# A change to a kernel

A Trainium2 kernel in Tile for eight cores. Each change is traced through the code before it is run; then its result is given, and at the end why.

## The inputs

From the reference program:

~~~python
D_MODEL = 1024
BATCH = 1
SEQ = 2048
DEPTH = 1
HEAD_DIM = 64
ATT_Q_HEADS = 6
ATT_KV_HEADS = 2
ATT_GROUP = ATT_Q_HEADS // ATT_KV_HEADS
RET_HEADS = 6
POOL_WIDTH = D_MODEL - (ATT_Q_HEADS + RET_HEADS) * HEAD_DIM
POOL_WINDOWS = (2, 4, 8, 16)
POOL_GROUPS = len(POOL_WINDOWS)
POOL_GROUP_WIDTH = POOL_WIDTH // POOL_GROUPS
WINDOW = 128
BLOCK = 128
RET_CHUNK = 128
N_BUCKETS = 32
MAX_DISTANCE = 128
D_FF = 4 * D_MODEL
RMS_EPS = 1e-6
ROPE_BASE = 10000.0
NEG_INF = -1e30
ATT_Q_W = ATT_Q_HEADS * HEAD_DIM
ATT_KV_W = ATT_KV_HEADS * HEAD_DIM
RET_W = RET_HEADS * HEAD_DIM
IN_SIZES = (ATT_Q_W, ATT_KV_W, ATT_KV_W, RET_W, RET_W, RET_W, RET_W, POOL_WIDTH)
IN_WIDTH = sum(IN_SIZES)
SPLIT_POINTS = tuple(int(v) for v in np.cumsum(IN_SIZES)[:-1])
MIX_WIDTH = ATT_Q_W + RET_W + POOL_WIDTH
kernel_name = "hybrid_swa_retention_pool_block"
_drawn_inputs = setup_float32
def setup_float32(seed: int = 0) -> dict:
    key = jax.random.key(0)
    ks = jax.random.split(key, 12)
    f32 = jnp.float32
    nrm = lambda k, s: jax.random.normal(k, s, dtype=f32)
    return {
        "x": nrm(ks[0], (BATCH, SEQ, D_MODEL)),
        "attn_norm_g": 1.0 + 0.1 * nrm(ks[1], (DEPTH, D_MODEL)),
        "w_in": nrm(ks[2], (DEPTH, D_MODEL, IN_WIDTH)) * D_MODEL ** -0.5,
        "attn_sinks": 0.5 * nrm(ks[3], (DEPTH, ATT_Q_HEADS)),
        "rel_bias": 0.5 * nrm(ks[4], (N_BUCKETS, ATT_Q_HEADS)),
        "pool_w": nrm(ks[5], (DEPTH, POOL_GROUPS, POOL_GROUP_WIDTH, POOL_GROUP_WIDTH)) * POOL_GROUP_WIDTH ** -0.5,
        "pool_scale": 1.0 + 0.1 * nrm(ks[6], (DEPTH, POOL_WIDTH)),
        "w_out": nrm(ks[7], (DEPTH, MIX_WIDTH, D_MODEL)) * MIX_WIDTH ** -0.5,
        "mlp_norm_g": 1.0 + 0.1 * nrm(ks[8], (DEPTH, D_MODEL)),
        "w_up": nrm(ks[9], (DEPTH, D_MODEL, D_FF)) * D_MODEL ** -0.5,
        "w_down": nrm(ks[10], (DEPTH, D_FF, D_MODEL)) * D_FF ** -0.5,
        "final_norm_g": 1.0 + 0.1 * nrm(ks[11], (D_MODEL,)),
    }
def setup_float32(seed=0):
    import zlib
    import numpy as np
    out = dict(_drawn_inputs(seed))
    spreads = {}
    factors = {'attn_sinks': 8.0}
    for name, (base, spread) in spreads.items():
        noise = np.random.default_rng([zlib.crc32(name.encode()), seed]).standard_normal(out[name].shape)
        drawn = base * np.exp(spread * noise) if base else spread * noise
        out[name] = __import__('jax').numpy.asarray(drawn.astype(out[name].dtype))
    for name, factor in factors.items():
        out[name] = (out[name] * factor).astype(out[name].dtype)
    return out
def setup_inputs():
    return {k: jnp.asarray(v).astype(jnp.bfloat16) for k, v in setup_float32(0).items()}
~~~

## The kernel

This version passes the check below.

~~~python
from contextlib import ExitStack
import ml_dtypes
import numpy as np
import concourse.bass as bass
from concourse.kernels.custom_comms.operand import DstId, remote_transfer
from concourse.libnrt import TRN2_NUM_CORES_PER_NODE, PhysicalAddress, get_dma_mask_from_physical, logical_to_physical_core_id
from concourse import mybir
from concourse.masks import make_identity
F32 = mybir.dt.float32
BF = mybir.dt.bfloat16
AF = mybir.ActivationFunctionType
ALU = mybir.AluOpType
AX = mybir.AxisListType
ET = mybir.EngineType
EPS = 1e-6
NEG = -8e30
GROUPS = [list(range(8))]
def _gather_routes(slot):
    phys = [logical_to_physical_core_id(lg, slot, trn_type="TRN2") for lg in range(TRN2_NUM_CORES_PER_NODE)]
    routes = {}
    for lg, ph in enumerate(phys):
        dst = phys[lg - lg % 8]
        routes[ph] = (lg % 8, dst, get_dma_mask_from_physical(ph, dst))
    total = {}
    for _, dst, mask in routes.values():
        total[dst] = total.get(dst, 0) + bin(mask).count("1")
    return {ph: r + (total[r[1]],) for ph, r in routes.items()}
def input_shard_spec():
    return {}
def _bf(a):
    return np.ascontiguousarray(np.asarray(a, np.float32).astype(ml_dtypes.bfloat16))
def _gammas():
    return 1.0 - 2.0 ** (-5.0 - np.arange(6, dtype=np.float64))
def _rot_table():
    inv = (1.0 / (np.float32(10000.0) ** np.linspace(0.0, 1.0, 32, dtype=np.float32))).astype(np.float32)
    ang = (np.arange(2048, dtype=np.float32)[:, None] * inv[None, :]).astype(np.float32).astype(np.float64)
    t = (np.arange(2048) % 256).astype(np.float64)[:, None] + 1.0
    g = _gammas()[None, :]
    dec = np.stack([0.125 * g ** (-t), g ** t], axis=1)
    trig = np.stack([np.cos(ang), np.sin(ang)], axis=1)
    tab = dec[:, :, None, :, None] * trig[:, None, :, None, :]
    return _bf(tab.reshape(2048, 768))
def _mask_table():
    j = np.arange(128)[:, None]
    i = np.arange(128)[None, :]
    return _bf(np.concatenate([(i >= j).astype(np.float32), np.eye(128)[::-1]], axis=1))
def _core_table():
    g = _gammas()
    tab = np.zeros((8, 128, 50), np.float64)
    for c in range(8):
        for p in range(3):
            for hh in range(2):
                d = g[2 * p + hh] ** (256.0 * (c - 4))
                tab[c, hh * 64:(hh + 1) * 64, p] = 1.0 / d
                tab[c, hh * 64:(hh + 1) * 64, 3 + p] = d
        tab[c, :, 6:6 + c] = 1.0
        for t, ws in enumerate(((2, 4), (8, 16))):
            for hh, w in enumerate(ws):
                n = np.arange(16) + 1.0
                cnt = np.minimum(n, w) if c == 0 else np.full(16, float(w))
                tab[c, hh * 64:(hh + 1) * 64, 14 + t * 16:30 + t * 16] = w / cnt
                tab[c, hh * 64:(hh + 1) * 64, 48 + t] = 1.0 / w
        tab[c, :, 46] = NEG if c == 0 else 0.0
        tab[c, :, 47] = 0.0 if c == 0 else 1.0
    return tab.reshape(1024, 50).astype(np.float32)
def _bucket_table():
    dist = 255 - np.arange(512)
    n = np.maximum(dist, 0)
    large = 16 + (np.log(np.maximum(n, 1) / 16) / np.log(128 / 16) * 16).astype(np.int64)
    b = np.where(n < 16, n, np.minimum(large, 31))
    tab = np.zeros((33, 512), np.float32)
    ok = (dist >= 0) & (dist < 128)
    tab[b[ok], np.arange(512)[ok]] = 8.0
    tab[32, ~ok] = NEG
    return _bf(tab)
def kernel(tc, ins, outs):
    nc = tc.nc
    v, s, g, pe, sy = nc.vector, nc.scalar, nc.gpsimd, nc.tensor, nc.sync
    x, out = ins["x"], outs[0]
    w_in, w_out, w_up, w_down = ins["w_in"], ins["w_out"], ins["w_up"], ins["w_down"]
    rot_d = nc.inline_tensor(_rot_table(), name="rot_tab")
    mask_d = nc.inline_tensor(_mask_table(), name="mask_tab")
    core_d = nc.inline_tensor(_core_table(), name="core_tab")
    buck_d = nc.inline_tensor(_bucket_table(), name="buck_tab")
    skew_d = nc.dram_tensor("skew", [6, 512], BF)
    with (
        tc.sbuf_pool(name="keep", bufs=1) as keep,
        tc.psum_pool(name="ps", bufs=8) as pp,
        tc.manual_schedule(engines={ET.PE, ET.DVE, ET.Activation, ET.Pool, ET.SP}),
    ):
        def bank(shape, dt=F32):
            return pp.tile(shape, dt, name="bk", tag="bk")
        x_sb = keep.tile([128, 2, 1024], BF, name="x_sb")
        yT = keep.tile([128, 8, 256], BF, name="yT")
        x1 = keep.tile([128, 2, 1024], F32, name="x1")
        def wchunk(k, n):
            return keep.tile([128, k, n], BF, name="wch", tag="wch", bufs=13, padded_shape=[128, 4096 // n, n] if 4096 % n == 0 else None)
        ident = keep.tile([128, 128], BF, name="ident")
        cols = keep.tile([128, 18], F32, name="cols")
        epsc = keep.tile([128, 1], F32, name="epsc")
        r2 = keep.tile([128, 2], F32, name="r2")
        with tc.sbuf_pool(name="early", bufs=1) as ep, tc.sbuf_pool(name="tmp", bufs=2) as tp:
            xp = ep.tile([128, 1024], BF, name="xp")
            xT = ep.tile([128, 8, 384], BF, name="xT")
            rows = ep.tile([18, 128], BF, name="rows")
            maskt = ep.tile([128, 256], BF, name="maskt")
            tri, flip = maskt[:, 0:128], maskt[:, 128:256]
            cot = ep.tile([128, 50], F32, name="cot")
            rot = ep.tile([128, 2, 2, 2, 192], BF, name="rot")
            brev = ep.tile([128, 2, 6, 256], BF, name="brev")
            sink = ep.tile([128, 6], BF, name="sink")
            nsink = ep.tile([128, 6], F32, name="nsink")
            pw = ep.tile([128, 2, 128], BF, name="pw")
            ones_b = ep.tile([128, 128], BF, name="ones_b")
            buck = ep.tile([33, 512], BF, name="buck")
            relb = ep.tile([33, 6], BF, name="relb")
            rvec = ep.tile([6, 512], BF, name="rvec")
            def load_in(eng, lo, hi, parts=1, between=()):
                tl = wchunk(8, hi - lo)
                kn = 8 // parts
                for c in range(parts):
                    if c:
                        between[c - 1]()
                    (eng if c == 0 else sy).dma_start(out=tl[:, c * kn:(c + 1) * kn, :], in_=w_in[0, c * kn * 128:(c + 1) * kn * 128, lo:hi].rearrange("(k p) n -> p k n", p=128))
                return tl
            def cols_of(tiles):
                def w(kt, a, b):
                    for lo, tl in tiles:
                        n = tl.shape[2]
                        if lo <= a and b <= lo + n:
                            return tl[:, kt, a - lo:b - lo]
                    raise AssertionError((a, b))
                return w
            zero = ep.tile([128, 512], BF, name="zero")
            v.memset(zero[:], 0.0)
            g.dma_start(out=relb[0:32, :], in_=ins["rel_bias"][:, :])
            g.memset(relb[32:33, :], 1.0)
            make_identity(nc, ident[:])
            regs = []
            def load_x():
                pid = sy.partition_id()
                tok0 = pid * 256
                tokp = (pid * 256 + 1920) % 2048
                regs.extend((pid, tok0, tokp))
                for b in range(2):
                    sy.dma_start(out=x_sb[:, b, :], in_=x[0, bass.ds(tok0 + b * 128, 128), :])
            def load_small():
                s.dma_start(out=buck[:], in_=buck_d[:, :])
                s.dma_start(out=rows[0:8, :], in_=ins["attn_norm_g"][0, :].rearrange("(k p) -> k p", p=128))
                s.preload_act_table_set("natural_log_exp_and_others")
                load_x()
            w0l = load_in(s, 0, 256, 2, (load_small,))
            pid, tok0, tokp = regs
            w0 = cols_of([(0, w0l), (256, load_in(sy, 256, 512))])
            v.memset(epsc[:], EPS)
            v.memset(ones_b[:], 1.0)
            sy.dma_start(out=xp[:], in_=x[0, bass.ds(tokp, 128), :])
            g.dma_start(out=maskt[:], in_=mask_d[:, :])
            g.dma_start(out=rows[8:16, :], in_=ins["mlp_norm_g"][0, :].rearrange("(k p) -> k p", p=128))
            g.dma_start(out=rows[16:18, :], in_=ins["pool_scale"][0, :].rearrange("(k p) -> k p", p=128))
            g.dma_start(out=sink[:], in_=ins["attn_sinks"][0, :].partition_broadcast(128))
            warm = bank([128, 512])
            def warm_up(n):
                for i in range(n):
                    pe.matmul(warm[:], lhsT=zero[:, 0:128], rhs=zero[:], start=True, stop=True)
            warm_up(6)
            pb = bank([6, 512])
            pe.matmul(pb[:], lhsT=relb[:], rhs=buck[:], start=True, stop=True)
            v.tensor_copy(out=rvec[:], in_=pb[:])
            sy.dma_start(out=cot[:], in_=core_d[bass.ds(pid * 128, 128), :])
            sy.dma_start(out=skew_d[:, :], in_=rvec[:])
            w2k = load_in(sy, 1024, 1408)
            sy.dma_start(out=brev[:, 1, :, :], in_=bass.AP(skew_d, 0, [[1, 128], [512, 6], [1, 256]]))
            sy.dma_start(out=rot[:].rearrange("p b k t n -> p b (k t n)"), in_=rot_d[bass.ds(tok0, 256), :].rearrange("(b p) n -> p b n", p=128))
            w2 = cols_of([(0, w2k), (384, load_in(sy, 1408, 1792))])
            w4 = cols_of([(0, load_in(sy, 2176, 2432))])
            w1 = cols_of([(0, load_in(sy, 512, 1024))])
            w3 = cols_of([(0, load_in(sy, 1792, 2176))])
            wot, wut, wdt = [], [], []
            def load_out(c):
                wot.append(wchunk(4, 1024))
                sy.dma_start(out=wot[c][:], in_=w_out[0, c * 512:(c + 1) * 512, :].rearrange("(k p) n -> p k n", p=128))
            def load_up(c):
                sy.dma_start(out=wut[c][:], in_=w_up[0, :, c * 512:(c + 1) * 512].rearrange("(k p) n -> p k n", p=128))
            def load_down(c):
                wdt.append(wchunk(4, 1024))
                sy.dma_start(out=wdt[c][:], in_=w_down[0, c * 512:(c + 1) * 512, :].rearrange("(k p) n -> p k n", p=128))
            load_out(0)
            pc = bank([128, 18], BF)
            pe.transpose(pc[:, 0:8], rows[0:8, :], ident[0:8, 0:8])
            v.tensor_copy(out=cols[:, 0:8], in_=pc[:, 0:8])
            def x_tile(b):
                return xp[:, :] if b == 0 else x_sb[:, b - 1, :]
            ssq = ep.tile([128, 3], F32, name="ssq")
            rinv = ep.tile([128, 3], F32, name="rinv")
            nrinv = ep.tile([128, 3], F32, name="nrinv")
            lnt = ep.tile([128, 3], F32, name="lnt")
            dg = ep.tile([128, 3, 2, 128], BF, name="dg")
            junk = tp.tile([128, 1024], BF, name="junk", tag="junk", bufs=1)
            junk1 = tp.tile([128, 1024], BF, name="junk1", tag="junk1", bufs=1)
            def row_scale(lo, hi):
                s.activation(out=lnt[:, lo:hi], in_=ssq[:, lo:hi], func=AF.Ln, scale=1.0 / 1024, bias=epsc[:])
                s.activation(out=rinv[:, lo:hi], in_=lnt[:, lo:hi], func=AF.Exp, scale=-0.5)
            def x_T(b, i):
                pt = bank([128, 4, 128], BF)
                for k in range(4):
                    pe.transpose(pt[:, k, :], x_tile(b)[:, (4 * i + k) * 128:(4 * i + k + 1) * 128], ident[:])
                return pt
            def x_T_out(b, i, pt, eng):
                if eng is v:
                    v.tensor_tensor(out=xT[:, 4 * i:4 * i + 4, b * 128:(b + 1) * 128], in0=pt[:],
                                    in1=cols[:, 4 * i:4 * i + 4].unsqueeze(2).to_broadcast([128, 4, 128]), op=ALU.mult)
                else:
                    for k in range(4):
                        kt = 4 * i + k
                        s.activation(out=xT[:, kt, b * 128:(b + 1) * 128], in_=pt[:, k, :], func=AF.Copy, scale=cols[:, kt:kt + 1])
            s.activation(out=junk[:], in_=x_tile(1), func=AF.Square, accum_out=ssq[:, 1:2])
            pts = {}
            for b in (1, 2):
                for i in range(2):
                    pts[b, i] = x_T(b, i)
            x_T_out(1, 0, pts[1, 0], v)
            x_T_out(1, 1, pts[1, 1], v)
            x_T_out(2, 0, pts[2, 0], s)
            x_T_out(2, 1, pts[2, 1], v)
            s.activation(out=junk[:], in_=x_tile(2), func=AF.Square, accum_out=ssq[:, 2:3])
            row_scale(1, 3)
            s.activation(out=junk[:], in_=x_tile(0), func=AF.Square, accum_out=ssq[:, 0:1])
            row_scale(0, 1)
            wdiag = ep.tile([128, 8, 128], BF, name="wdiag")
            g.memset(pw[:], 0.0)
            for t in range(2):
                for hh in range(2):
                    g.dma_start(out=pw[hh * 64:hh * 64 + 64, t, hh * 64:hh * 64 + 64], in_=ins["pool_w"][0, 2 * t + hh, :, :])
            g.tensor_tensor(out=wdiag[:], in0=ident[:].unsqueeze(1).to_broadcast([128, 8, 128]),
                            in1=cot[:, 6:14].unsqueeze(2).to_broadcast([128, 8, 128]), op=ALU.mult)
            pwA = ep.tile([128, 2, 128], BF, name="pwA")
            pwB = ep.tile([128, 2, 128], BF, name="pwB")
            rb = ep.tile([128, 384], F32, name="rb")
            kN = ep.tile([128, 384], BF, name="kN")
            kX = ep.tile([128, 384], BF, name="kX")
            qT = ep.tile([128, 3, 256], BF, name="qT")
            pq = [bank([128, 2, 256]), bank([128, 256])]
            def wmm(dst, w, lo, t0, t1=384):
                for kt in range(8):
                    pe.matmul(dst, lhsT=w(kt, lo, lo + 128), rhs=xT[:, kt, t0:t1], start=(kt == 0), stop=(kt == 7))
            prb = None
            def rb_diag(b):
                v.tensor_scalar(out=dg[:, b, 0, :], in0=ident[:], scalar1=rinv[:, b:b + 1], scalar2=None, op0=ALU.mult)
                v.scalar_tensor_tensor(out=dg[:, b, 1, :], in0=ident[:], scalar=rinv[:, b:b + 1], in1=dg[:, b, 0, :], op0=ALU.mult, op1=ALU.subtract)
            def rb_mm(b):
                for i in range(2):
                    pe.matmul(prb[:, b * 128:(b + 1) * 128], lhsT=ones_b[:], rhs=dg[:, b, i, :], start=(i == 0), stop=(i == 1))
            for b in (1, 2):
                rb_diag(b)
            for b in range(2):
                for j in range(2):
                    wmm(pq[0][:, j, b * 128:(b + 1) * 128], w0, j * 128, 128 + b * 128, 256 + b * 128)
            wmm(pq[1][:], w0, 256, 128)
            prb = bank([128, 384])
            for b in (1, 2):
                rb_mm(b)
            ppt = [x_T(0, i) for i in range(2)]
            s.copy(out=rb[:, 128:384], in_=prb[:, 128:384])
            x_T_out(0, 0, ppt[0], s)
            x_T_out(0, 1, ppt[1], v)
            v.tensor_tensor(out=qT[:, 0:2, :], in0=pq[0][:], in1=rb[:, 128:384].unsqueeze(1).to_broadcast([128, 2, 256]), op=ALU.mult)
            pka = bank([128, 384])
            wmm(pka[:, 128:384], w0, 384, 128)
            rb_diag(0)
            g.tensor_scalar(out=nrinv[:], in0=rinv[:], scalar1=-1.0, scalar2=None, op0=ALU.mult)
            v.tensor_tensor(out=kN[:, 128:384], in0=pka[:, 128:384], in1=rb[:, 128:384], op=ALU.mult)
            def tokmm(ps, b, w, lo, hi, kts=range(8)):
                for kt in kts:
                    pe.matmul(ps, lhsT=xT[:, kt, b * 128:(b + 1) * 128], rhs=w(kt, lo, hi), start=(kt == 0), stop=(kt == 7))
            pk = [None, None]
            pk[0] = bank([128, 384])
            tokmm(pk[0][:], 1, w2, 0, 384, range(4))
            wmm(pka[:, 0:128], w0, 384, 0, 128)
            rb_mm(0)
            s.copy(out=rb[:, 0:128], in_=prb[:, 0:128])
            v.tensor_tensor(out=qT[:, 2, :], in0=pq[1][:], in1=rb[:, 128:384], op=ALU.mult)
            v.tensor_tensor(out=kN[:, 0:128], in0=pka[:, 0:128], in1=rb[:, 0:128], op=ALU.mult)
            for kv in range(2):
                s.copy(out=kX[64 - kv * 64:128 - kv * 64, :], in_=kN[kv * 64:kv * 64 + 64, :])
            v.tensor_scalar(out=brev[:, 0, :, 0:128], in0=brev[:, 1, :, 0:128], scalar1=cot[:, 46:47], scalar2=None, op0=ALU.add)
            v.tensor_copy(out=brev[:, 0, :, 128:256], in_=brev[:, 1, :, 128:256])
            v.tensor_scalar(out=nsink[:], in0=sink[:], scalar1=-1.0, scalar2=None, op0=ALU.mult)
            units = [(hh, b, None) for b in (1, 0) for hh in range(2)] + [(hh, None, 2) for hh in range(2)]
            members = {u: ([(p, u[1]) for p in range(2)] if u[2] is None else [(2, b) for b in range(2)]) for u in units}
            sc = {}
            for i in range(0, 6, 2):
                for u in units[i:i + 2]:
                    hh, b, h2 = u
                    sc[u] = bank([128, 2, 256])
                    pe.matmul(sc[u][:], lhsT=flip, rhs=brev[:, b, hh:hh + 3:2, :] if h2 is None else brev[:, :, 4 + hh, :], start=True, stop=False)
                if i == 0:
                    tokmm(pk[0][:], 1, w2, 0, 384, range(4, 8))
                for m in range(2):
                    for u in units[i:i + 2]:
                        hh = u[0]
                        p, b = members[u][m]
                        lo = hh * 64
                        kk = kN if (2 * p + hh) // 3 == hh else kX
                        pe.matmul(sc[u][:, m, :], lhsT=qT[lo:lo + 64, p, b * 128:(b + 1) * 128],
                                  rhs=kk[lo:lo + 64, b * 128:b * 128 + 256], start=False, stop=(m == 1))
            mx = ep.tile([128, 2, 6], F32, name="mx")
            negm = ep.tile([128, 2, 6], F32, name="negm")
            den = ep.tile([128, 2, 6], F32, name="den")
            esk = ep.tile([128, 2, 6], F32, name="esk")
            def heads(tile_, u):
                hh, b, h2 = u
                return tile_[:, b, hh:hh + 3:2] if h2 is None else tile_[:, :, 4 + hh]
            prob = {}
            def softmax(u):
                hh, b, h2 = u
                nsk = nsink[:, hh:hh + 3:2] if h2 is None else nsink[:, 4 + hh:5 + hh].to_broadcast([128, 2])
                pr = ep.tile([128, 2, 256], BF, name=f"prob{units.index(u)}")
                v.tensor_reduce(out=heads(mx, u), in_=sc[u][:], axis=AX.X, op=ALU.max)
                v.scalar_tensor_tensor(out=heads(negm, u), in0=heads(mx, u), scalar=-0.125, in1=nsk, op0=ALU.mult, op1=ALU.min)
                for m in range(2):
                    p, bb = members[u][m]
                    h = 2 * p + hh
                    s.activation(out=pr[:, m, :], in_=sc[u][:, m, :], func=AF.Exp, scale=0.125, bias=negm[:, bb, h:h + 1], accum_out=den[:, bb, h:h + 1])
                prob[u] = pr
            vR = ep.tile([128, 2, 384], BF, name="vR")
            kR = ep.tile([128, 2, 384], BF, name="kR")
            qR = ep.tile([128, 2, 384], BF, name="qR")
            kRT = ep.tile([128, 3, 256], BF, name="kRT")
            qRT = ep.tile([128, 3, 256], BF, name="qRT")
            vA = ep.tile([128, 3, 128], BF, name="vA")
            def rotary(ps, b, which, dst):
                ta = tp.tile([128, 384], BF, name="rota", tag="rota")
                tb = tp.tile([128, 384], BF, name="rotb", tag="rotb")
                pv = ps.rearrange("p (a two) -> p a two", two=2)
                tav, tbv, dv = (t_.rearrange("p (a two) -> p a two", two=2) for t_ in (ta[:], tb[:], dst))
                cosv = rot[:, b, which, 0, :].unsqueeze(2).to_broadcast([128, 192, 2])
                v.scalar_tensor_tensor(out=tav, in0=pv, scalar=rinv[:, b + 1:b + 2], in1=cosv, op0=ALU.mult, op1=ALU.mult)
                for e in range(2):
                    v.scalar_tensor_tensor(out=tbv[:, :, e], in0=pv[:, :, 1 - e], scalar=rinv[:, b + 1:b + 2], in1=rot[:, b, which, 1, :], op0=ALU.mult, op1=ALU.mult)
                g.tensor_tensor(out=dv[:, :, 0], in0=tav[:, :, 0], in1=tbv[:, :, 0], op=ALU.subtract)
                g.tensor_tensor(out=dv[:, :, 1], in0=tav[:, :, 1], in1=tbv[:, :, 1], op=ALU.add)
            S_all = ep.tile([128, 8, 192], BF, name="S_all")
            coll = ExitStack()
            cc = coll.enter_context(tc.collective(replica_groups=GROUPS, shared_outs=[S_all[:]], sems=1))
            softmax(units[0])
            softmax(units[1])
            pk[1] = bank([128, 384])
            tokmm(pk[1][:], 2, w2, 0, 384)
            softmax(units[2])
            rotary(pk[0][:], 0, 0, kR[:, 0, :])
            softmax(units[3])
            rotary(pk[1][:], 1, 0, kR[:, 1, :])
            for b in range(2):
                pv_ = bank([128, 384])
                tokmm(pv_[:], b + 1, w2, 384, 768)
                softmax(units[4 + b])
                s.activation(out=vR[:, b, :], in_=pv_[:], func=AF.Copy, scale=rinv[:, b + 1:b + 2])
            u_ = ep.tile([128, 2, 272], BF, name="u_")
            s2 = ep.tile([128, 2, 272], F32, name="s2")
            s4 = ep.tile([128, 272], F32, name="s4")
            s8 = ep.tile([128, 272], F32, name="s8")
            win = ep.tile([128, 2, 256], BF, name="win")
            def vq(b):
                pvq = bank([128, 512])
                tokmm(pvq[:], b + 1, w1, 0, 512)
                s.activation(out=vA[:, b + 1, :], in_=pvq[:, 0:128], func=AF.Copy, scale=rinv[:, b + 1:b + 2])
                rotary(pvq[:, 128:512], b, 1, qR[:, b, :])
            pT = {}
            def prob_T(u, eng):
                pt = bank([128, 2, 2, 128], BF)
                for m in range(2):
                    for jb in range(2):
                        pe.transpose(pt[:, m, jb, :], prob[u][:, m, jb * 128:(jb + 1) * 128], ident[:])
                t_ = ep.tile([128, 2, 2, 128], BF, name=f"pT{units.index(u)}")
                if eng is s:
                    s.copy(out=t_[:], in_=pt[:])
                else:
                    v.tensor_copy(out=t_[:], in_=pt[:])
                pT[u] = t_
            def rT(src, dst, b, eng):
                pt = bank([128, 3, 128], BF)
                for p in range(3):
                    pe.transpose(pt[:, p, :], src[:, b, p * 128:(p + 1) * 128], ident[:])
                if eng is s:
                    s.copy(out=dst[:, :, b * 128:(b + 1) * 128], in_=pt[:])
                else:
                    v.tensor_copy(out=dst[:, :, b * 128:(b + 1) * 128], in_=pt[:])
            gz = ep.tile([128, 2, 384], BF, name="gz")
            gn = ep.tile([128, 2, 384], F32, name="gn")
            pg = [None, None]
            def gate_in(b):
                pg[b] = bank([128, 384])
                tokmm(pg[b][:], b + 1, w3, 0, 384)
                v.tensor_scalar(out=gn[:, b, :], in0=pg[b][:], scalar1=nrinv[:, b + 1:b + 2], scalar2=40.0, op0=ALU.mult, op1=ALU.min)
            def gate_act(b, i):
                if i == 0:
                    s.activation(out=gn[:, b, :], in_=gn[:, b, :], func=AF.Exp)
                elif i == 1:
                    s.activation(out=gn[:, b, :], in_=gn[:, b, :], func=AF.Ln, bias=1.0)
                else:
                    s.activation(out=gn[:, b, :], in_=gn[:, b, :], func=AF.Exp, scale=-1.0)
            def gate_out(b):
                v.scalar_tensor_tensor(out=gz[:, b, :], in0=pg[b][:], scalar=rinv[:, b + 1:b + 2], in1=gn[:, b, :], op0=ALU.mult, op1=ALU.mult)
            y = ep.tile([128, 2, 768], BF, name="y")
            st_ = ep.tile([128, 6, 384], BF, name="st_")
            def inner(p):
                pss = [bank([128, 384]), bank([128, 384])]
                for hh in range(2):
                    lo = hh * 64
                    pe.matmul(pss[hh][:, 0:256], lhsT=kRT[lo:lo + 64, p, 0:128], rhs=qRT[lo:lo + 64, p, 0:256], start=True, stop=True)
                for hh in range(2):
                    lo = hh * 64
                    pe.matmul(pss[hh][:, 256:384], lhsT=kRT[lo:lo + 64, p, 128:256], rhs=qRT[lo:lo + 64, p, 128:256], start=True, stop=True)
                for hh in range(2):
                    h = 2 * p + hh
                    dst = st_[:, h, :].rearrange("p (a n) -> p a n", a=3)
                    src = pss[hh][:].rearrange("p (a n) -> p a n", a=3)
                    v.tensor_tensor(out=dst[:, 0:3:2, :], in0=src[:, 0:3:2, :], in1=tri.unsqueeze(1).to_broadcast([128, 2, 128]), op=ALU.mult)
                    s.copy(out=dst[:, 1, :], in_=src[:, 1, :])
            def att_out(b):
                po = bank([128, 6, 64])
                for u in units:
                    hh, ub, h2 = u
                    if h2 is None and ub != b:
                        continue
                    for m in range(2):
                        p, bb = members[u][m]
                        if bb != b:
                            continue
                        h = 2 * p + hh
                        for jb in range(2):
                            pe.matmul(po[:, h, :], lhsT=pT[u][:, m, jb, :], rhs=vA[:, b + jb, (h // 3) * 64:(h // 3) * 64 + 64], start=(jb == 0), stop=(jb == 1))
                v.tensor_tensor(out=y[:, b, 0:384].rearrange("p (h d) -> p h d", h=6), in0=po[:],
                                in1=den[:, b, :].unsqueeze(2).to_broadcast([128, 6, 64]), op=ALU.mult)
            def y_T(b, part, eng):
                pt = bank([128, 3, 128], BF)
                for p in range(3):
                    c = part * 384 + p * 128
                    pe.transpose(pt[:, p, :], y[:, b, c:c + 128], ident[:])
                dst = yT[:, part * 3:part * 3 + 3, b * 128:(b + 1) * 128]
                if eng is s:
                    s.copy(out=dst, in_=pt[:])
                else:
                    v.tensor_copy(out=dst, in_=pt[:])
            sq = [ep.tile([128, 6, 64], F32, name=f"sq{b}") for b in range(2)]
            ms = ep.tile([128, 2, 6], F32, name="ms")
            rpo = {}
            def ret_mm(b):
                po = rpo[b] = bank([128, 6, 64])
                for p in range(3):
                    pe.matmul(po[:, 2 * p:2 * p + 2, :].rearrange("p a b -> p (a b)"), lhsT=qRT[:, p, b * 128:(b + 1) * 128], rhs=Rb[:, p, :], start=True, stop=False)
                    for h in (2 * p, 2 * p + 1):
                        for jb in range(b + 1):
                            c = 256 if (b, jb) == (1, 1) else b * 128
                            pe.matmul(po[:, h, :], lhsT=st_[:, h, c:c + 128], rhs=vR[:, jb, h * 64:h * 64 + 64], start=False, stop=(jb == b and h % 2 == 1))
            def ret_sq(b):
                s.activation(out=sq[b][:], in_=rpo[b][:], func=AF.Square)
                v.tensor_reduce(out=ms[:, b, :], in_=sq[b][:], axis=AX.X, op=ALU.add)
            def ret_ms(b):
                s.activation(out=ms[:, b, :], in_=ms[:, b, :], func=AF.Ln, scale=1.0 / 64, bias=epsc[:])
                s.activation(out=ms[:, b, :], in_=ms[:, b, :], func=AF.Exp, scale=-0.5)
            def ret_scale(b):
                po = rpo[b]
                v.tensor_tensor(out=y[:, b, 384:768].rearrange("p (h d) -> p h d", h=6), in0=po[:], in1=ms[:, b, :].unsqueeze(2).to_broadcast([128, 6, 64]), op=ALU.mult)
                v.tensor_tensor(out=y[:, b, 384:768], in0=y[:, b, 384:768], in1=gz[:, b, :], op=ALU.mult)
            ph = {}
            def proj(b, n, kts, last):
                if (b, n) not in ph:
                    ph[b, n] = bank([128, 512])
                for i, kt in enumerate(kts):
                    pe.matmul(ph[b, n][:], lhsT=yT[:, kt, b * 128:(b + 1) * 128], rhs=wot[kt // 4][:, kt % 4, n * 512:(n + 1) * 512],
                              start=(i == 0 and not last), stop=(last and i == len(kts) - 1))
            prob_T(units[0], s)
            prob_T(units[1], v)
            prob_T(units[2], s)
            prob_T(units[3], v)
            vq(0)
            pu = bank([128, 3, 128])
            for p in range(3):
                for b in range(2):
                    pe.matmul(pu[:, p, :], lhsT=kR[:, b, p * 128:(p + 1) * 128], rhs=vR[:, b, p * 128:(p + 1) * 128], start=(b == 0), stop=(b == 1))
            S_own = ep.tile([128, 3, 64], BF, name="S_own")
            for hh in range(2):
                lo = hh * 64
                v.tensor_tensor(out=S_own[lo:lo + 64, :, :], in0=pu[lo:lo + 64, :, lo:lo + 64], in1=cot[lo:lo + 64, 0:3].unsqueeze(2).to_broadcast([64, 3, 64]), op=ALU.mult)
            inc = cc.remote_dma_broadcast_einops(S_all[:], S_own[:].rearrange("p a b -> p (a b)"), remote_sem=cc.sems[0], repeat="R p f -> S p R f")
            load_out(1)
            for c in range(8):
                wut.append(wchunk(8, 512))
                if c == 0:
                    g.memset(wut[0][0:1, 0, 0:1], 0.0)
                load_up(c)
            for c in range(8):
                load_down(c)
            pc = bank([128, 18], BF)
            pe.transpose(pc[:], rows[:], ident[0:18, 0:18])
            v.tensor_copy(out=cols[:, 8:18], in_=pc[:, 8:18])
            Rb = ep.tile([128, 3, 128], BF, name="Rb")
            g.memset(Rb[:], 0.0)
            prob_T(units[4], s)
            prob_T(units[5], s)
            v.tensor_tensor(out=esk[:], in0=negm[:], in1=nsink[:].unsqueeze(1).to_broadcast([128, 2, 6]), op=ALU.subtract)
            s.activation(out=esk[:], in_=esk[:], func=AF.Exp)
            vq(1)
            v.tensor_tensor(out=den[:], in0=den[:], in1=esk[:], op=ALU.add)
            v.reciprocal(out=den[:], in_=den[:])
            cc.wait_inc(cc.sems[0], inc, acquire=[S_all[:]])
            coll.close()
            pvp = bank([128, 128])
            tokmm(pvp[:], 0, w1, 0, 128)
            s.activation(out=vA[:, 0, :], in_=pvp[:], func=AF.Copy, scale=rinv[:, 0:1])
            rT(kR, kRT, 0, s)
            rT(kR, kRT, 1, s)
            for t in range(2):
                pup = bank([128, 272])
                wmm(pup[:], w4, t * 128, 112)
                v.tensor_tensor(out=u_[:, t, :], in0=pup[:], in1=rb[:, 112:384], op=ALU.mult)
            g.tensor_scalar(out=u_[:, :, 0:16], in0=u_[:, :, 0:16], scalar1=cot[:, 47:48], scalar2=None, op0=ALU.mult)
            g.tensor_tensor(out=s2[:, :, 1:272], in0=u_[:, :, 1:272], in1=u_[:, :, 0:271], op=ALU.add)
            g.tensor_tensor(out=pwA[:], in0=pw[:], in1=cot[:, 48:50].unsqueeze(2).to_broadcast([128, 2, 128]), op=ALU.mult)
            g.tensor_scalar(out=pwB[:], in0=pw[:], scalar1=-1.0, scalar2=None, op0=ALU.mult)
            g.tensor_tensor(out=s4[:, 3:272], in0=s2[:, 1, 3:272], in1=s2[:, 1, 1:270], op=ALU.add)
            g.tensor_tensor(out=win[64:128, 0, :], in0=s2[64:128, 0, 16:272], in1=s2[64:128, 0, 14:270], op=ALU.add)
            g.tensor_tensor(out=win[0:64, 1, :], in0=s4[0:64, 16:272], in1=s4[0:64, 12:268], op=ALU.add)
            g.tensor_tensor(out=s8[64:128, 7:272], in0=s4[64:128, 7:272], in1=s4[64:128, 3:268], op=ALU.add)
            g.tensor_tensor(out=win[64:128, 1, :], in0=s8[64:128, 16:272], in1=s8[64:128, 8:264], op=ALU.add)
            g.tensor_copy(out=win[0:64, 0, :], in_=s2[0:64, 0, 16:272])
            g.tensor_tensor(out=win[:, :, 0:16], in0=win[:, :, 0:16], in1=cot[:, 14:46].rearrange("p (t n) -> p t n", t=2), op=ALU.mult)
            rT(qR, qRT, 0, v)
            rT(qR, qRT, 1, s)
            att_out(0)
            att_out(1)
            for p in range(3):
                inner(p)
            gate_in(0)
            pR = bank([128, 3, 64])
            for r in range(8):
                pe.matmul(pR[:].rearrange("p a b -> p (a b)"), lhsT=wdiag[:, r, :], rhs=S_all[:, r, :], start=(r == 0), stop=(r == 7))
            for hh in range(2):
                lo = hh * 64
                v.tensor_tensor(out=Rb[lo:lo + 64, :, lo:lo + 64], in0=pR[lo:lo + 64, :, :], in1=cot[lo:lo + 64, 3:6].unsqueeze(2).to_broadcast([64, 3, 64]), op=ALU.mult)
            for i in range(3):
                gate_act(0, i)
            y_T(0, 0, v)
            y_T(1, 0, v)
            gate_in(1)
            ret_mm(0)
            ret_mm(1)
            gate_out(0)
            ret_sq(0)
            gate_act(1, 0)
            ret_sq(1)
            gate_act(1, 1)
            ret_ms(0)
            gate_act(1, 2)
            ret_ms(1)
            ret_scale(0)
            gate_out(1)
            ret_scale(1)
            for n in range(2):
                proj(0, n, (0, 1, 2), False)
            pm = bank([128, 2, 256])
            for t in range(2):
                pe.matmul(pm[:, t, :], lhsT=pwA[:, t, :], rhs=win[:, t, :], start=True, stop=False)
                pe.matmul(pm[:, t, :], lhsT=pwB[:, t, :], rhs=u_[:, t, 16:272], start=False, stop=True)
            for t in range(2):
                s.activation(out=yT[:, 6 + t, :], in_=pm[:, t, :], func=AF.Copy, scale=cols[:, 16 + t:17 + t])
            for n in range(2):
                proj(1, n, (0, 1, 2), False)
            y_T(0, 1, s)
            y_T(1, 1, v)
        with tc.sbuf_pool(name="late", bufs=1, reuse_waits="tile") as lp:
            x1b = lp.tile([128, 2, 1024], BF, name="x1b", tag="x1b")
            x1T = lp.tile([128, 8, 256], BF, name="x1T")
            aT = lp.tile([128, 32, 256], BF, name="aT")
            ss2 = lp.tile([128, 2], F32, name="ss2")
            junk2 = lp.tile([128, 1024], BF, name="junk2")
            pieces = ((0, 128, 1), (128, 64, 2), (192, 32, 4), (224, 32, 4))
            got = [lp.tile([128, 8, 1024 // ng], BF, name=f"got{i}") for i, (_, _, ng) in enumerate(pieces)]
            gfc = {ng: lp.tile([128, 1024 // ng], BF, name=f"gf{ng}") for ng in (1, 2, 4)}
            pair = {ng: lp.tile([128, 128], F32, name=f"pair{ng}") for ng in (2, 4)}
            x1p = lp.tile([128, 2, 1024], BF, name="x1p")
            rr2 = lp.tile([128, 2], F32, name="rr2")
            r2c = lp.tile([128, 4], F32, name="r2c")
            lr2c = lp.tile([128, 4], F32, name="lr2c")
            for ng in (1, 2, 4):
                m, w = 128 // ng, 1024 // ng
                for q in range(ng):
                    g.dma_start(out=gfc[ng][q * m:q * m + m, :], in_=ins["final_norm_g"][q * w:(q + 1) * w].partition_broadcast(m))
            for ng in (2, 4):
                m = 128 // ng
                for q in range(ng):
                    g.tensor_scalar(out=pair[ng][q * m:q * m + m, :].rearrange("p (a b) -> p a b", a=ng),
                                    in0=ident[q * m:q * m + m, q * m:q * m + m].unsqueeze(1).to_broadcast([m, ng, m]),
                                    scalar1=1.0 / 1024, scalar2=None, op0=ALU.mult)
            def x1_T(b, n):
                pt = bank([128, 4, 128], BF)
                for k in range(4):
                    kt = n * 4 + k
                    pe.transpose(pt[:, k, :], x1b[:, b, kt * 128:(kt + 1) * 128], ident[:])
                v.tensor_tensor(out=x1T[:, n * 4:n * 4 + 2, b * 128:(b + 1) * 128], in0=pt[:, 0:2, :],
                                in1=cols[:, 8 + n * 4:10 + n * 4].unsqueeze(2).to_broadcast([128, 2, 128]), op=ALU.mult)
                for k in range(2, 4):
                    kt = n * 4 + k
                    s.activation(out=x1T[:, kt, b * 128:(b + 1) * 128], in_=pt[:, k, :], func=AF.Copy, scale=cols[:, 8 + kt:9 + kt])
            def x1_out(b, n):
                sl = slice(n * 512, (n + 1) * 512)
                v.tensor_tensor(out=x1[:, b, sl], in0=ph[b, n][:], in1=x_sb[:, b, sl], op=ALU.add)
                s.copy(out=x1b[:, b, sl], in_=x1[:, b, sl])
            for i, (b, n) in enumerate(((0, 0), (0, 1), (1, 0), (1, 1))):
                proj(b, n, (6, 7, 3, 4, 5), True)
                x1_out(b, n)
                if i in (1, 2):
                    x1_T(0, i - 1)
            def up(pz, t2, t0, t1):
                for t in range(2):
                    c = (t2 * 2 + t) * 128
                    for kt in range(8):
                        pe.matmul(pz[:, t, t0:t1], lhsT=wut[c // 512][:, kt, c % 512:c % 512 + 128], rhs=x1T[:, kt, t0:t1], start=(kt == 0), stop=(kt == 7))
            def relu2(pz, t2):
                rl = lp.tile([128, 2, 256], F32, name="rl", tag="rl", bufs=3)
                s.activation(out=rl[:], in_=pz[:], func=AF.Relu)
                v.tensor_tensor(out=aT[:, t2 * 2:t2 * 2 + 2, :], in0=pz[:], in1=rl[:], op=ALU.mult)
            pzs = [bank([128, 2, 256]) for _ in range(3)]
            up(pzs[0], 0, 0, 128)
            x1_T(1, 0)
            up(pzs[1], 1, 0, 128)
            x1_T(1, 1)
            up(pzs[2], 2, 0, 128)
            for b in range(2):
                s.activation(out=junk2[:], in_=x1[:, b, :], func=AF.Square, accum_out=ss2[:, b:b + 1])
            for t2 in range(3):
                up(pzs[t2], t2, 128, 256)
                relu2(pzs[t2], t2)
            v.tensor_scalar(out=rr2[:], in0=ss2[:], scalar1=1.0 / 1024, scalar2=EPS, op0=ALU.mult, op1=ALU.add)
            v.reciprocal(out=r2[:], in_=rr2[:])
            g.tensor_scalar(out=x1[:, 1, :], in0=x1[:, 1, :], scalar1=rr2[:, 1:2], scalar2=None, op0=ALU.mult)
            g.tensor_copy(out=x1p[:, 0, :], in_=x1[:, 1, :])
            g.tensor_tensor(out=x1p[:, 1, :], in0=x1[:, 1, :], in1=x1p[:, 0, :], op=ALU.subtract)
            for t2 in range(3, 16):
                pz = bank([128, 2, 256])
                up(pz, t2, 0, 256)
                relu2(pz, t2)
            for i, (t0, m, ng) in enumerate(pieces):
                for q in range(ng if i else 0):
                    p0, b = t0 % 128, t0 // 128
                    g.tensor_copy(out=r2c[q * m:q * m + m, i:i + 1], in_=r2[p0:p0 + m, b:b + 1])
            s.activation(out=lr2c[:, 1:4], in_=r2c[:, 1:4], func=AF.Ln)
            obs = [lp.tile([128, 1024 // ng], BF, name=f"ob{i}") for i, (_, _, ng) in enumerate(pieces)]
            st3 = [lp.tile([128, 4], F32, name=f"st{i}") for i in range(len(pieces))]
            tgs = [lp.tile([128, 1024 // ng], F32, name=f"tg{i}") for i, (_, _, ng) in enumerate(pieces)]
            def down(i, mid=None):
                t0, m, ng = pieces[i]
                w = 1024 // ng
                if i == 0:
                    pds = [bank([128, 512]), bank([128, 512])]
                else:
                    pds = [bank([128, w])]
                for k2 in range(2 if i else 0):
                    for n in range(ng):
                        pe.matmul(pds[0][n * m:n * m + m, :], lhsT=ident[:, t0 - 128:t0 - 128 + m], rhs=x1p[:, k2, n * w:(n + 1) * w], start=(k2 == 0), stop=False)
                for kt in range(32):
                    if kt == 14 and mid is not None:
                        mid()
                    for n in range(max(ng, 2)):
                        o = pds[n][:] if i == 0 else pds[0][n * m:n * m + m, :]
                        ww = 512 if i == 0 else w
                        pe.matmul(o, lhsT=aT[:, kt, t0:t0 + m], rhs=wdt[kt // 4][:, kt % 4, n * ww:(n + 1) * ww], start=(i == 0 and kt == 0), stop=(kt == 31))
                if i:
                    s.activation(out=junk2[:, 0:w], in_=pds[0][:], func=AF.Square, scale=r2c[:, i:i + 1], accum_out=st3[i][:, 0:1])
                    v.tensor_tensor(out=tgs[i][:], in0=pds[0][:], in1=gfc[ng][:], op=ALU.mult)
                    return
                x2 = lp.tile([128, 1024], F32, name="x2", tag="x1b")
                for n, pd in enumerate(pds):
                    sl = slice(n * 512, (n + 1) * 512)
                    v.scalar_tensor_tensor(out=x2[:, sl], in0=pd[:], scalar=r2[:, 0:1], in1=x1[:, 0, sl], op0=ALU.mult, op1=ALU.add)
                    s.activation(out=junk2[:, sl], in_=x2[:, sl], func=AF.Square, accum_out=st3[i][:, n:n + 1])
                    v.tensor_tensor(out=tgs[i][:, sl], in0=x2[:, sl], in1=gfc[ng][:, sl], op=ALU.mult)
            def scale(i):
                t0, m, ng = pieces[i]
                st = st3[i]
                if i == 0:
                    v.tensor_tensor(out=st[:, 2:3], in0=st[:, 0:1], in1=st[:, 1:2], op=ALU.add)
                    s.activation(out=st[:, 2:3], in_=st[:, 2:3], func=AF.Ln, scale=1.0 / 1024, bias=epsc[:])
                else:
                    pn = bank([128, 2])
                    pe.matmul(pn[:, 0:1], lhsT=pair[ng][:], rhs=st[:, 0:1], start=True, stop=True)
                    s.activation(out=st[:, 2:3], in_=pn[:, 0:1], func=AF.Ln, bias=epsc[:])
                s.activation(out=st[:, 3:4], in_=st[:, 2:3], func=AF.Exp, scale=-0.5, bias=lr2c[:, i:i + 1] if i else 0.0)
                h = 512 // ng
                v.tensor_scalar(out=obs[i][:, 0:h], in0=tgs[i][:, 0:h], scalar1=st[:, 3:4], scalar2=None, op0=ALU.mult)
                s.activation(out=obs[i][:, h:2 * h], in_=tgs[i][:, h:2 * h], func=AF.Copy, scale=st[:, 3:4])
            down(0)
            scale(0)
            down(1)
            down(2, lambda: scale(1))
            down(3, lambda: scale(2))
            scale(3)
            routes = [_gather_routes(slot) for slot in range(2)]
            with tc.collective(replica_groups=GROUPS, shared_outs=[t_[:] for t_ in got], sems=len(pieces)) as cc:
                for arm in tc.SwitchCoreId([ET.Pool, ET.SP, ET.Activation], n=256):
                    rank, dst, mask, total = routes[arm.node_id_4 & 1][arm.pa.phys]
                    pa = PhysicalAddress.from_phys(dst)
                    for i, (t0, m, ng) in enumerate(pieces):
                        cc.remote_dma_fused([remote_transfer(dst_ids=[DstId(rid=pa.rid, pnc=pa.pnc)], dma_engine_mask=mask,
                                                             remote_sem=cc.sems[i].sem, src=obs[i][:], dst=got[i][:, rank, :])])
                        if rank == 0:
                            w = 1024 // ng
                            cc.wait_inc(cc.sems[i], total, acquire=[got[i][:]])
                            ov = out[0, :, :].rearrange("(r t) n -> t r n", r=8)[t0:t0 + m]
                            for q in range(ng):
                                (sy, s)[q % 2 if i == len(pieces) - 1 else 0].dma_start(out=ov[:, :, q * w:(q + 1) * w], in_=got[i][q * m:q * m + m, :, :])
~~~

## The check

Each version is built for the chip and then run in the instruction-level simulator with its race detector on. The run must end, and the outputs must be finite and agree with the reference within bounds. A version can fail by a data race, a semaphore race, a deadlock, NaN or inf, wrong values, a read of memory that it has not written, or a refusal by the build. The simulator fills memory that was never written with NaN and refuses most reads of bytes that still belong to an earlier tile. Tile gives a tile its slot at its first write; tiles of one tag take their slots in the order in which the code first writes them, while other ready work may be reordered; a deadlock over slots is found when the kernel is built.

## Change 1, to the kernel above

~~~diff
--- before.py
+++ after.py
@@ -23,7 +23,8 @@
         routes[ph] = (lg % 8, dst, get_dma_mask_from_physical(ph, dst))
     total = {}
     for _, dst, mask in routes.values():
-        total[dst] = total.get(dst, 0) + bin(mask).count("1")
+        if ph != dst:
+            total[dst] = total.get(dst, 0) + bin(mask).count("1")
     return {ph: r + (total[r[1]],) for ph, r in routes.items()}
 def input_shard_spec():
     return {}
@@ -111,7 +112,7 @@
             sink = ep.tile([128, 6], BF, name="sink")
             nsink = ep.tile([128, 6], F32, name="nsink")
             pw = ep.tile([128, 2, 128], BF, name="pw")
-            ones_b = ep.tile([128, 128], BF, name="ones_b")
+            ones_f = ep.tile([128, 128], F32, name="ones_f")
             buck = ep.tile([33, 512], BF, name="buck")
             relb = ep.tile([33, 6], BF, name="relb")
             rvec = ep.tile([6, 512], BF, name="rvec")
@@ -153,7 +154,7 @@
             pid, tok0, tokp = regs
             w0 = cols_of([(0, w0l), (256, load_in(sy, 256, 512))])
             v.memset(epsc[:], EPS)
-            v.memset(ones_b[:], 1.0)
+            v.memset(ones_f[:], 1.0)
             sy.dma_start(out=xp[:], in_=x[0, bass.ds(tokp, 128), :])
             g.dma_start(out=maskt[:], in_=mask_d[:, :])
             g.dma_start(out=rows[8:16, :], in_=ins["mlp_norm_g"][0, :].rearrange("(k p) -> k p", p=128))
@@ -195,7 +196,7 @@
             rinv = ep.tile([128, 3], F32, name="rinv")
             nrinv = ep.tile([128, 3], F32, name="nrinv")
             lnt = ep.tile([128, 3], F32, name="lnt")
-            dg = ep.tile([128, 3, 2, 128], BF, name="dg")
+            dg = ep.tile([128, 3, 128], F32, name="dg")
             junk = tp.tile([128, 1024], BF, name="junk", tag="junk", bufs=1)
             junk1 = tp.tile([128, 1024], BF, name="junk1", tag="junk1", bufs=1)
             def row_scale(lo, hi):
@@ -244,22 +245,15 @@
             def wmm(dst, w, lo, t0, t1=384):
                 for kt in range(8):
                     pe.matmul(dst, lhsT=w(kt, lo, lo + 128), rhs=xT[:, kt, t0:t1], start=(kt == 0), stop=(kt == 7))
-            prb = None
-            def rb_diag(b):
-                v.tensor_scalar(out=dg[:, b, 0, :], in0=ident[:], scalar1=rinv[:, b:b + 1], scalar2=None, op0=ALU.mult)
-                v.scalar_tensor_tensor(out=dg[:, b, 1, :], in0=ident[:], scalar=rinv[:, b:b + 1], in1=dg[:, b, 0, :], op0=ALU.mult, op1=ALU.subtract)
-            def rb_mm(b):
-                for i in range(2):
-                    pe.matmul(prb[:, b * 128:(b + 1) * 128], lhsT=ones_b[:], rhs=dg[:, b, i, :], start=(i == 0), stop=(i == 1))
             for b in (1, 2):
-                rb_diag(b)
+                v.tensor_scalar(out=dg[:, b, :], in0=ident[:], scalar1=rinv[:, b:b + 1], scalar2=None, op0=ALU.mult)
             for b in range(2):
                 for j in range(2):
                     wmm(pq[0][:, j, b * 128:(b + 1) * 128], w0, j * 128, 128 + b * 128, 256 + b * 128)
             wmm(pq[1][:], w0, 256, 128)
             prb = bank([128, 384])
             for b in (1, 2):
-                rb_mm(b)
+                pe.matmul(prb[:, b * 128:(b + 1) * 128], lhsT=ones_f[:], rhs=dg[:, b, :], start=True, stop=True)
             ppt = [x_T(0, i) for i in range(2)]
             s.copy(out=rb[:, 128:384], in_=prb[:, 128:384])
             x_T_out(0, 0, ppt[0], s)
@@ -267,7 +261,7 @@
             v.tensor_tensor(out=qT[:, 0:2, :], in0=pq[0][:], in1=rb[:, 128:384].unsqueeze(1).to_broadcast([128, 2, 256]), op=ALU.mult)
             pka = bank([128, 384])
             wmm(pka[:, 128:384], w0, 384, 128)
-            rb_diag(0)
+            v.tensor_scalar(out=dg[:, 0, :], in0=ident[:], scalar1=rinv[:, 0:1], scalar2=None, op0=ALU.mult)
             g.tensor_scalar(out=nrinv[:], in0=rinv[:], scalar1=-1.0, scalar2=None, op0=ALU.mult)
             v.tensor_tensor(out=kN[:, 128:384], in0=pka[:, 128:384], in1=rb[:, 128:384], op=ALU.mult)
             def tokmm(ps, b, w, lo, hi, kts=range(8)):
@@ -277,7 +271,7 @@
             pk[0] = bank([128, 384])
             tokmm(pk[0][:], 1, w2, 0, 384, range(4))
             wmm(pka[:, 0:128], w0, 384, 0, 128)
-            rb_mm(0)
+            pe.matmul(prb[:, 0:128], lhsT=ones_f[:], rhs=dg[:, 0, :], start=True, stop=True)
             s.copy(out=rb[:, 0:128], in_=prb[:, 0:128])
             v.tensor_tensor(out=qT[:, 2, :], in0=pq[1][:], in1=rb[:, 128:384], op=ALU.mult)
             v.tensor_tensor(out=kN[:, 0:128], in0=pka[:, 0:128], in1=rb[:, 0:128], op=ALU.mult)
@@ -699,15 +693,20 @@
             scale(3)
             routes = [_gather_routes(slot) for slot in range(2)]
             with tc.collective(replica_groups=GROUPS, shared_outs=[t_[:] for t_ in got], sems=len(pieces)) as cc:
-                for arm in tc.SwitchCoreId([ET.Pool, ET.SP, ET.Activation], n=256):
+                for arm in tc.SwitchCoreId([ET.Pool, ET.SP], n=256):
                     rank, dst, mask, total = routes[arm.node_id_4 & 1][arm.pa.phys]
                     pa = PhysicalAddress.from_phys(dst)
+                    if rank == 0:
+                        cc.wait_entry_barrier(synchronizes=[t_[:] for t_ in got])
                     for i, (t0, m, ng) in enumerate(pieces):
-                        cc.remote_dma_fused([remote_transfer(dst_ids=[DstId(rid=pa.rid, pnc=pa.pnc)], dma_engine_mask=mask,
-                                                             remote_sem=cc.sems[i].sem, src=obs[i][:], dst=got[i][:, rank, :])])
+                        if rank == 0:
+                            g.tensor_copy(out=got[i][:, 0, :], in_=obs[i][:])
+                        else:
+                            cc.remote_dma_fused([remote_transfer(dst_ids=[DstId(rid=pa.rid, pnc=pa.pnc)], dma_engine_mask=mask,
+                                                                 remote_sem=cc.sems[i].sem, src=obs[i][:], dst=got[i][:, rank, :])])
                         if rank == 0:
                             w = 1024 // ng
                             cc.wait_inc(cc.sems[i], total, acquire=[got[i][:]])
                             ov = out[0, :, :].rearrange("(r t) n -> t r n", r=8)[t0:t0 + m]
                             for q in range(ng):
-                                (sy, s)[q % 2 if i == len(pieces) - 1 else 0].dma_start(out=ov[:, :, q * w:(q + 1) * w], in_=got[i][q * m:q * m + m, :, :])
+                                sy.dma_start(out=ov[:, :, q * w:(q + 1) * w], in_=got[i][q * m:q * m + m, :, :])
~~~

### Trace

1. The hunks, in order.
 - `_gather_routes`: `if ph != dst:` now guards `total[dst] = ...`, the count that later goes to `cc.wait_inc`.
 - `ones_b` (BF) becomes `ones_f` (F32, [128,128]); its memset follows.
 - `dg` goes from [128,3,2,128] BF to [128,3,128] F32.
 - `rb_diag` and `rb_mm` go; one `tensor_scalar` per block and one fp32 matmul per block into `prb` replace them.
 - The tail: `SwitchCoreId` loses `ET.Activation`; rank 0 gains `cc.wait_entry_barrier`; rank 0 fills `got[i][:, 0, :]` with `g.tensor_copy` in place of a remote DMA; output DMAs are all on `sy`.

2. The space. `ones_f` is 512 bytes per partition against 256. `dg` is 3·128·4 = 1536 against 3·2·128·2 = 1536. The growth is 256 bytes.
 - `keep`: 4096 + 4096 + 8192 + 13·8192 + 256 + about 100 = about 123,236.
 - `early`: `xp` to `rvec` and `zero` come to about 22,264; `dg` to `qT` add about 9,216; `prob` and the small statistics 6,336; `vR,kR,qR,kRT,qRT,vA,S_all` 11,520; `u_` to `win` 6,464; `pT` 6,144; `gz,gn,y,st_,sq` 15,360; `ms,S_own,Rb` 1,200. That is about 78,500.
 - `tmp`: two junk tiles 4096 plus 4·768 = 3072, so 7,168.
 - The sum is about 208,900 before the change, about 209,160 after. The Trainium skill's SBUF page gives about 208 KiB usable, 212,992 bytes. About 3,800 remain, and rounding small tiles to 32 bytes costs a few hundred at most. It fits.

3. The new names. Is any reader left on `ones_b` or on a four-index `dg`? The readers were `rb_mm` and `rb_diag`, both deleted, and their three call sites are replaced. `ones_f` is written by `v.memset(ones_f[:], 1.0)` before every matmul. `dg[:, 1]` and `dg[:, 2]` are written before the loop that reads them, and `dg[:, 0]` before the matmul into `prb[:, 0:128]`. The `rinv` values come from `row_scale(1, 3)` and `row_scale(0, 1)`, both earlier.

4. The arithmetic. The old code split `rinv` into a bf16 part and a bf16 remainder and accumulated two products. Now the diagonal is fp32: bf16 `ident` times fp32 `rinv`, written in fp32. Both matmul operands are fp32, the same kind that `pair[ng]` with `st[:, 0:1]` uses. Each column of `prb` sums one non-zero entry and 127 zeros, so the value is `rinv` in fp32 precision. Nothing is lost against the split form.

5. The bank of `prb`. Does the late matmul with `start=True` on columns 0:128 harm columns 128:384? It clears written-bits of that bank, not data, and the 128:384 group already closed with `stop=True`; its values were copied to `rb` and nothing accumulates there afterwards. The columns stay disjoint. This closes.

6. The Pool copy. `got[i][:, 0, :]` is [128, 1024//ng] BF and `obs[i]` has the same shape and dtype, both in SBUF, so GpSimd may touch them. `obs[i]` halves come from Vector and Scalar work in `scale(i)`, and Tile tracks both producers. The output read on `sy` of `got[i]` follows the copy as an ordinary tracked read-after-write. The other seven ranks write slots 1 to 7, so bytes do not overlap. The barrier's inner workings are not printed; nothing rests on them below.

7. Engines of the arms. With Activation gone from the switch, no arm line may issue on `s`; the only such line, `(sy, s)[q % 2 ...]`, became `sy.dma_start`. The list agrees with Pool and SP.

8. The count. Which `ph` does `if ph != dst` test? The loop is `for _, dst, mask in routes.values():`, which binds only `dst` and `mask`. The name `ph` was last bound by `for lg, ph in enumerate(phys)`, an ordinary loop in the same function, so it keeps its last value: `phys[127]`, with 16 chips of 8 cores. The comprehension in the return has its own `ph` and is later.
 - First trip: the entry for lg 0 has `dst = phys[0]`; the test is `phys[127] != phys[0]`, true, so the leader's own mask is added.
 - Middle trip: lg 64 has `dst = phys[64]`; the test compares `phys[127]`, true, added.
 - Last trip: lg 127 has `dst = phys[120]`; true, added.
 - A false result needs `phys[127]` to equal a leader `phys[8k]`. 127 is not a multiple of 8, and the map is one to one, since `routes` is keyed by physical id per core. So the guard never drops anything.
 So `total[dst]` is still the popcount over all eight ranks, leader included, unchanged from before.

9. The increments that arrive. Before, eight ranks each sent for every `i`, and the wait for the sum of eight popcounts was met, so a send raises `cc.sems[i]` by its mask's popcount, the leader's send to itself included. That send also carried data, so its mask is non-empty: m0 ≥ 1. Now rank 0 takes the `g.tensor_copy` branch, which has no semaphore argument. Ranks 1 to 7 still send. For i = 0 `cc.sems[0]` stops at total − m0. For instance, were each mask two engines, 14 would arrive and 16 be awaited. The same holds for i = 1, 2 and 3.

10. Can another increment make up the gap? Each `cc.sems[i]` is its own semaphore with one send per rank, and no other printed line increments it. The wait sits ahead of the output DMAs, so rank 0 never stores the first piece and never leaves the collective. No schedule changes that.

11. Weighing. The fp32 diagonal, the space, the bank and the Pool copy all close. The stale `ph` leaves the awaited count whole while the leader's share is no longer sent, which is certain on every schedule. The forecast is that rank 0 waits for ever at `cc.wait_inc(cc.sems[0], total, ...)`; a check in the builder on increments could report it earlier, but no printed line shows one.

Verdict before the run: it deadlocks (chance of passing: 3 in 100).

### Result

The version deadlocked.

~~~text
concourse.bass_interp.DeadlockException: Deadlock detected!
 Core 0 deadlocked waiting for Sem97 (barrier_Pool_Activation_PE_DVE_SP_release), sem=0 is_ge 1 in instruction I-8967
 Core 0 deadlocked waiting for Sem97 (barrier_Pool_Activation_PE_DVE_SP_release), sem=0 is_ge 1 in instruction I-8969
~~~

## Trying a fix

Steps 8 to 10 found the fault: the stale `ph` leaves the leader's popcount in `total`, while rank 0 no longer sends. Core 0's awaited count falls short, so its engines likely never all arrive and `Sem97`, the release awaited by I-8967 and I-8969, stays at 0.

~~~diff
--- before.py
+++ after.py
@@ -23,5 +23,5 @@
         routes[ph] = (lg % 8, dst, get_dma_mask_from_physical(ph, dst))
     total = {}
-    for _, dst, mask in routes.values():
+    for ph, (_, dst, mask) in routes.items():
         if ph != dst:
             total[dst] = total.get(dst, 0) + bin(mask).count("1")
~~~

The loop now binds `ph` to each sender's own physical id, so `if ph != dst` drops exactly the leader's mask, and `total` equals the increments of the seven ranks that still send, for every piece and both slots. No space or tile changes. The remaining risk is what the deadlock hid: the local copy beside remote writes, and `cc.wait_entry_barrier` inside one arm only. The slots are disjoint, so a pass is expected. Chance of passing: 88 in 100.

The patched version passed the check.

By the code the awaited count now equals the seven remaining shares, and the pass bears out that it is reached; the patched version was not run on a chip. The patch cures the fault and gives up nothing of the change. The forecast's "inside one arm only" is false: `if rank == 0:` puts `cc.wait_entry_barrier` in the arm of each leader among the 256. The fp32 diagonal and the Pool copy passed along with it; no run tested them alone.

## Why change 1 failed

The rule that decides the case: an awaited count larger than the sum of the increments that are sent is never reached. Before the change, `total` summed eight masks and all eight ranks sent, so sum and sends agreed. A chip would hang too: the Trainium skill's page on hangs names unsatisfiable semaphore waits as a cause (not run).

The trace in hindsight. The forecast of a deadlock was right, and step 8 decided it, with step 9 setting seven sends against eight shares.

Step 11 misplaces the block: "rank 0 waits for ever at `cc.wait_inc(cc.sems[0], total, ...)`". The call executes nothing; the DMA that reads `got[0]` waits, so step 10's "The wait sits ahead of the output DMAs" holds in effect. The missing share and the hang stand regardless.

Step 3 miscounts the call sites of `rb_diag` and `rb_mm`: there are four, not three, and the diff replaces all four, so its closing stands. The byte sums of step 2 recount. Step 11's doubt about an earlier report by the builder is settled: the simulator reported the deadlock. The patched version's pass supports the closings on space, the fp32 diagonal, the bank of `prb` and the Pool copy, in the simulator.

To carry over. When a sender is replaced by a local copy and a filter is meant to drop its share of the awaited count, check which loop binds each name in the filter, then compare the sum with the sends that remain.
